# A change to a kernel

A Trainium2 kernel in Tile. Each change is traced through the code before it is run; then its result is given, and at the end why.

## The inputs

From the reference program:

~~~python
D_MODEL = 1024
BATCH = 1
SEQ = 512
DEPTH = 2
N_A_LAYERS = DEPTH // 2
N_B_LAYERS = DEPTH - N_A_LAYERS
D_FF = ((8 * D_MODEL // 3 + 255) // 256) * 256
N_FFN_PER_LAYER = 2
POOL_WINDOWS = (2, 4, 8, 16)
POOL_GROUPS = len(POOL_WINDOWS)
POOL_GROUP_DIM = D_MODEL // POOL_GROUPS
ATTN_GROUPS = ((128, 1), (512, 4), (2048, 16))
N_ATTN_GROUPS = len(ATTN_GROUPS)
HEAD_DIM = 64
HEADS_PER_GROUP = D_MODEL // (2 * HEAD_DIM)
QKV_WIDTH = N_ATTN_GROUPS * HEADS_PER_GROUP * HEAD_DIM
O_WIDTH = HEADS_PER_GROUP * HEAD_DIM
ROPE_THETA = 10000.0
N_NORMS_PER_LAYER = 6
RMS_EPS = 1e-6
NEG_BIG = -1e30
CTX_LEN = 256
GRID_W = 64
N_MIXERS = 4
GROUP_W = D_MODEL // N_MIXERS
D_MIX = GROUP_W * N_MIXERS
HG_DK = 64
HG_DV = 64
HG_HEADS = GROUP_W // HG_DV
HG_CHUNK = 64
GA_HEADS = GROUP_W // HEAD_DIM
GA_KV = GA_HEADS // 2
DF_V = 64
DF_QK = DF_V // 2
DF_HEADS = GROUP_W // DF_V
WN_HEADS = GROUP_W // HEAD_DIM
WN_KV = WN_HEADS // 2
WINDOW = 128
Q_BLOCK = 128
LN_EPS = 1e-5
def setup_inputs(seed=0):
    out = dict(first_inputs(seed))
    for name, value in second_inputs(seed + 1).items():
        if name != "x":
            out[name + "_2"] = value
    return out
def setup_inputs(seed=0):
    import zlib
    import numpy as np
    out = dict(_drawn_inputs(seed))
    spreads = {}
    factors = {'ctx_2': 8.0,
     'c_ctx_2': 4.564,
     'b_ada_2': 7.286,
     'hg_lb_logits_2': 8.0,
     'hg_norm_g_2': 8.0,
     'ga_q_norm_g_2': 8.0,
     'ga_k_norm_g_2': 8.0,
     'df_lambda_2': 8.0,
     'df_subln_g_2': 8.0,
     'wn_sink_2': 8.0}
    for name, (base, spread) in spreads.items():
        noise = np.random.default_rng([zlib.crc32(name.encode()), seed]).standard_normal(out[name].shape)
        drawn = base * np.exp(spread * noise) if base else spread * noise
        out[name] = __import__('jax').numpy.asarray(drawn.astype(out[name].dtype))
    for name, factor in factors.items():
        out[name] = (out[name] * factor).astype(out[name].dtype)
    return out
~~~

## The kernel

This version passes the check below. Parts that the changes do not touch are left out, as marked.

~~~python
import copy
import itertools
import math
from contextlib import ExitStack, contextmanager
import numpy as np
import concourse.bass as bass
import concourse.tile as tile
from concourse import mybir
F32 = mybir.dt.float32
F32R = mybir.dt.float32r
I32 = mybir.dt.int32
AF = mybir.ActivationFunctionType
# ... lines 13 to 15 left out
P = 128
S = 512
D = 1024
NK = D // P
DFF = 2816
# ... lines 21 to 30 stand in the diff
WINDOWS = (2, 4, 8, 16)
def f32(a):
    return a.bitcast(F32)
def constants():
    c = {}
    c["ident"] = np.eye(P, dtype=np.float32)
    c["mean"] = np.full((P, P), 1.0 / D, np.float32)
# ... lines 38 to 48 left out
    c["invc"] = inv.reshape(P, 64)
    freq = np.float32(10000.0) ** (-np.arange(0, 64, 2, dtype=np.float32) / np.float32(64))
    c["freq"] = np.broadcast_to(freq.astype(np.float32), (P, 32)).copy()
    t = np.arange(S)
    for dim in (64, 32):
# ... lines 54 to 59 left out
        put = lambda a: np.ascontiguousarray(a.reshape(NT, P, dim).transpose(1, 0, 2)).reshape(P, NT * dim)
# ... lines 61 to 72 left out
    c["diag"] = (s64 == t64).astype(np.float32)
    reset = np.ones((P, S), np.float32)
# ... lines 75 to 77 left out
class Kernel:
    def __init__(self, ctx, tc, I, C, out):
        self.ctx, self.tc, self.nc, self.I, self.C, self.out = ctx, tc, tc.nc, I, C, out
        e = ctx.enter_context
# ... lines 82 to 87 stand in the diff
        st = ExitStack()
        return st, st.enter_context(self.tc.tile_pool(name=name, bufs=1, space=PSUM, reuse_waits="tile"))
    def pg(self):
        return self.ps.tile([P, 2, 512], F32, tag="s", bufs=2, name=self.name("pg"))
    def bank(self):
        return self.ps.tile([P, 512], F32, tag="s", bufs=4, name=self.name("bank"))
    def pm(self, dt=F32):
        return self.ps.tile([P, 512], dt, tag="m", bufs=self.mbufs, name=self.name("pm"))
    def pv(self):
        return self.ps.tile([P, 512], F32, tag="v", bufs=1, name=self.name("pv"))
    def pn(self):
        return self.ps.tile([P, 512], F32, tag="n", bufs=1, name=self.name("pn"))
    def const(self, k, dt=F32, pool=None):
        a = self.C[k]
        t = (pool or self.cpool).tile(list(a.shape), dt, name="c_" + k, tag="c_" + k)
        self.nc.sync.dma_start(t, a)
        return t
    def columns(self, rows_list, pool=None, ps=None):
        nc = self.nc
        tot = sum(r.shape[0] for r in rows_list)
# ... lines 108 to 110 left out
        for r in rows_list:
            nc.sync.dma_start(t[o:o + r.shape[0], :], r)
            o += r.shape[0]
        ps = self.pm() if ps is None else ps
        nc.tensor.transpose(ps[:, :tot], t, self.ident[:tot, :tot])
        c = pool.tile([P, tot], F32, name=self.name("cols"), tag=self.name("colst"))
        nc.vector.tensor_copy(c, ps[:, :tot])
        return c
    def raw(self, parts, shape):
        t = self.wpool.tile(shape, F32, tag="wr", bufs=self.wbufs[0], name=self.name("wr"))
# ... lines 121 to 137 stand in the diff
            for k in range(a, b):
                self.mm3(out, (h[:, k - a, :], l[:, k - a, :]), xs[k], k == ks[0][0], k == ks[-1][1] - 1)
    def mm3(self, out, w, x, first, last):
# ... lines 141 to 147 stand in the diff
        e = self.c1.enter_context
        self.dp = e(tc.tile_pool(name="d", bufs=1, space=bass.MemoryType.DRAM, reuse_waits="tile"))
        self.hp = e(tc.tile_pool(name="h", bufs=1, reuse_waits="tile"))
        self.wpool = e(tc.tile_pool(name="w", bufs=1, reuse_waits="tile"))
        self.xp = e(tc.tile_pool(name="x", bufs=1, reuse_waits="tile"))
        self.cb = ExitStack()
        e = self.cb.enter_context
        self.fp = e(tc.tile_pool(name="f", bufs=1, reuse_waits="tile"))
        self.k1 = e(tc.tile_pool(name="c1", bufs=1, reuse_waits="tile"))
        self.pp = e(tc.tile_pool(name="p", bufs=1, reuse_waits="tile"))
        self.tp = e(tc.tile_pool(name="t", bufs=1, reuse_waits="tile"))
        self.psx, self.ps = self.psum("ps1")
        self.mbufs = 1
    def close1(self):
        self.cb.close()
        self.psx.close()
# ... lines 164 to 176 stand in the diff
        half = self.k1.tile([P, 96], F32, name="half")
        nc.vector.tensor_scalar(half, cols[:, :96], 0.5, None, ALU.mult)
        self.hgain = lambda l, n, k: half[:, (l * 6 + n) * NK + k:(l * 6 + n) * NK + k + 1]
        self.eps = self.cpool.tile([P, 1], F32, name="eps")
        nc.vector.memset(self.eps, RMS_EPS)
        self.lneps = self.cpool.tile([P, 1], F32, name="lneps")
# ... lines 183 to 199 stand in the diff
        nc = self.nc
        xh = self.xp.tile([P, S], F32R, tag=f"xh{k}", bufs=1, name=self.name("xh"))
# ... lines 202 to 207 stand in the diff
        ps = self.pm()
        n = 2 * NT if both else NT
# ... lines 210 to 227 stand in the diff
        nc.scalar.activation(R, ps, AF.Copy)
        return r, R
    def squares(self, tiles):
        nc = self.nc
        acc = None
        for k, t in enumerate(tiles):
            sq = self.tmp("sq", 2)
            nc.scalar.activation(sq, t, AF.Square)
            if acc is None:
                acc = sq
            elif k < NK - 1:
                nw = self.tmp("acc", 2)
                nc.gpsimd.tensor_tensor(nw, acc, sq, ALU.add)
                acc = nw
            else:
# ... lines 243 to 249 stand in the diff
            nc.vector.tensor_tensor(t, f[k], R, ALU.mult)
            nc.vector.scalar_tensor_tensor(self.h[k], t, gain(k), self.h[k], ALU.mult, ALU.add)
            if nextgain is not None:
                xs.append(self.operand(nextgain, k))
            else:
                xs.append(after(self.h[k], k))
        if nextgain is None:
# ... lines 257 to 262 stand in the diff
        elif k < NK - 1:
            nw = self.tmp("acc", 2)
            self.nc.vector.tensor_tensor(nw, self._acc, sq, ALU.add)
            self._acc = nw
        else:
            return self._acc, sq
    def ffn(self, xs, R, Wg, Wu, Wd):
# ... lines 270 to 272 left out
        facc = [None] * NK
        gu = self._gu(xs, R, Wg, Wu)
        done = 0
        stats = None
        for r, ks in enumerate(rounds):
# ... lines 278 to 280 left out
            for f in range(NK):
                out = self.bank()
                self.dot(out, Wd, f * P, self._ptiles, ks)
                if r == 0:
                    facc[f] = self.fp.tile([P, S], F32, tag=f"facc{f}", bufs=1, name=self.name("facc"))
                    nc.scalar.activation(facc[f], out, AF.Copy)
                else:
                    nc.vector.tensor_tensor(facc[f], out, facc[f], ALU.add)
                if r == len(rounds) - 1:
# ... lines 290 to 295 stand in the diff
        for f in range(NF):
            slot = [self.bank(), self.bank()]
            if f == 0:
                first = slot
                continue
            if f == 1:
                for a, b in ks:
                    for g in range(2):
                        for n, W in enumerate((Wg, Wu)):
                            h, l = self.chunk(W, a, b, g * P)
# ... lines 306 to 308 left out
            else:
                for n, W in enumerate((Wg, Wu)):
# ... lines 311 to 313 left out
    def _act(self, f, slot, R):
        nc = self.nc
        a, t, b = self.tmp("a", 3), self.tmp("a", 3), self.tmp("b")
# ... lines 317 to 322 left out
    def ptile(self, tag):
        return self.pp.tile([P, S], F32, tag=tag, bufs=7, name=self.name(tag))
    def split_p(self, src):
        nc = self.nc
        ph = self.pp.tile([P, S], F32R, tag="ph", bufs=7, name=self.name("ph"))
        pl = self.pp.tile([P, S], F32R, tag="pl", bufs=7, name=self.name("pl"))
# ... lines 329 to 335 stand in the diff
        for a, b in ks:
            for f in range(4):
                h, l = self.chunk(W, a, b, f * P)
                for k in range(a, b):
                    self.mm3(outs[f], (h[:, k - a, :], l[:, k - a, :]), xs[k], k == 0, k == n - 1)
        for f in range(4):
            evac(f, outs[f])
        for f in range(4, NK):
# ... lines 344 to 349 stand in the diff
        def ev_u(f, out):
            g = f // 2
            w = WINDOWS[g]
            u = self.tmp("b", 2, n=S + 16)
# ... lines 354 to 356 left out
            while sh < w:
                lo += sh
                nw = self.tmp("a", 3, n=S + 16)
                nc.vector.tensor_tensor(nw[:, lo:], cur[:, lo:], cur[:, lo - sh:S + 16 - sh], ALU.add)
                cur, sh = nw, sh * 2
            p = self.tmp("t")
            nc.vector.scalar_tensor_tensor(p, cur[:, 16:], 1.0 / w, u[:, 16:], ALU.mult, ALU.subtract)
            nc.vector.tensor_tensor(p[:, :16], cur[:, 16:32], self.invc[:, 16 * g:16 * g + 16], ALU.mult)
            nc.vector.tensor_tensor(p[:, :16], p[:, :16], u[:, 16:32], ALU.subtract)
            pt[f] = self.split_p(p)
        self.gemm_a(I["pool_w_in"][0], xs, ev_u)
        wg = I["pool_w_group"][0].rearrange("g (k p) c -> p (g k) c", p=P)
        ys = []
        for f in range(NK):
            g, j = f // 2, f % 2
            if j == 0:
                w = self.split_w(self.raw([((slice(None),) * 3, wg[:, 2 * g:2 * g + 2])], [P, 2, 256]))
            out = self.bank()
            for k in range(2):
                self.mm3(out, [a[:, k, j * P:(j + 1) * P] for a in w], pt[2 * g + k], k == 0, k == 1)
            yh = self.xp.tile([P, S], F32R, tag=f"xh{f}", bufs=1, name=self.name("yh"))
            yl = self.xp.tile([P, S], F32R, tag=f"xl{f}", bufs=1, name=self.name("yl"))
# ... lines 379 to 384 stand in the diff
        facc = []
        stats = []
        def ev(f, out):
            if len(ys) == NK:
                t = self.fp.tile([P, S], F32, tag=f"facc{f}", bufs=1, name=self.name("facc"))
            else:
                t = self.ptile(("ph", "pl")[f // 4])
            nc.vector.tensor_copy(t, out)
            facc.append(t)
# ... lines 394 to 400 stand in the diff
        freq = self.const("freq", pool=self.k1)
        pi = self.k1.tile([P, NT], I32, name="pos_i")
        nc.sync.dma_start(pi, self.I["positions"].rearrange("o (j p) -> p (o j)", p=P), allow_slow_non_contiguous=True)
        pos = self.k1.tile([P, NT], F32, name="pos_f")
        nc.vector.tensor_copy(pos, pi)
        ang = self.k1.tile([P, NT, 32], F32, name="ang")
        nc.vector.tensor_tensor(ang, pos[:, :, None].broadcast_to([P, NT, 32]), freq[:, None, :].broadcast_to([P, NT, 32]), ALU.mult)
        c1, c2 = 6.28125, 0.0019350051879882812
        c3 = 2 * math.pi - c1 - c2
        tabs = []
        for nm, turn in (("sin", 0.0), ("cos", 0.25)):
            t = self.tmp("a", 3, n=128).rearrange("p (j c) -> p j c", j=NT)
            nc.vector.tensor_scalar(t, ang, 1 / (2 * math.pi), turn, ALU.mult, ALU.add)
            ni = self.tmp("b", 2, I32, n=128).rearrange("p (j c) -> p j c", j=NT)
            nc.vector.tensor_copy(ni, t)
            n = self.tmp("a", 3, n=128).rearrange("p (j c) -> p j c", j=NT)
            nc.vector.tensor_copy(n, ni)
            r = self.tmp("t", 2, n=128).rearrange("p (j c) -> p j c", j=NT)
            nc.vector.scalar_tensor_tensor(r, n, -c1, ang, ALU.mult, ALU.add)
            nc.vector.scalar_tensor_tensor(r, n, -c2, r, ALU.mult, ALU.add)
            nc.vector.scalar_tensor_tensor(r, n, -c3, r, ALU.mult, ALU.add)
            if turn:
                nc.vector.tensor_scalar(r, r, turn * 2 * math.pi, None, ALU.add)
            nc.vector.tensor_scalar(r, r, 3.1415925, -3.1415925, ALU.min, ALU.max)
            o = self.k1.tile([P, NT, 32], F32, name=nm)
            nc.scalar.activation(o, r, AF.Sin)
            tabs.append(o)
        self.sin1, self.cos1 = tabs
    def rope_tables(self, R, scale, tile):
        tabs = []
        for src in self.turns:
            t = tile()
            self.nc.vector.scalar_tensor_tensor(t, src, scale, R, ALU.mult, ALU.mult)
            tabs.append(t)
        return tabs
    def turn_tables(self, tabs):
        nc = self.nc
        self.turns = []
        for src, sign in zip(tabs, (-1.0, 1.0)):
            ps = self.bank()
            for j in range(NT):
                row = self.tmp("b", 2, n=P).rearrange("p (h u d) -> p h u d", h=2, u=2)
                for u in range(2):
                    nc.vector.tensor_scalar(row[:, :, u], src[:, j, None, :].broadcast_to([P, 2, 32]), 1.0 if u else sign, None, ALU.mult)
                nc.tensor.transpose(ps[:, j * P:(j + 1) * P], row.rearrange("p h u d -> p (h u d)"), self.ident)
            t = self.k1.tile([P, S], F32, name=self.name("turn"))
            nc.scalar.activation(t, ps, AF.Copy)
            self.turns.append(t)
        self.turns.reverse()
    def rotated(self, ps, tabs, g, out):
        nc = self.nc
        c, s = tabs
        t1, t2 = self.tmp("a", 3), self.tmp("b")
# ... lines 454 to 460 left out
    def qkv_chunk(self, W, k, c0, *where):
        return self.split_w(self.raw([((slice(None), g), W[k * P:(k + 1) * P, g * 512 + c0:g * 512 + c0 + P]) for g in range(3)], [P, 3, P]).rearrange("p g c -> p (g c)"), *where)
    def gemm_qkv(self, W, c0, xs):
        outs = [self.bank()[:, :384] for _ in range(NT)]
        for k in range(NK):
            h, l = self.qkv_chunk(W, k, c0)
            for j in range(NT):
                out = outs[j]
                xh, xl = (t[:, j * P:(j + 1) * P] for t in xs[k])
                mm = self.nc.tensor.matmul
                mm(out, xh, h, start=k == 0, stop=False)
                mm(out, xh, l, start=False, stop=False)
                mm(out, xl, h, start=False, stop=k == NK - 1)
        return outs
    def turned(self, rows, g):
        ps = self.pm()
        for j in range(NT):
            self.nc.tensor.transpose(ps[:, j * P:(j + 1) * P], rows[j][:, g * P:(g + 1) * P], self.ident)
# ... lines 479 to 481 left out
    def shared_kv(self, xs, Rc, R):
        nc, I = self.nc, self.I
        self.kT = self.dp.tile([12, P, S], F32, name="kT_d", tag="kT_d")
        self.vd = self.dp.tile([4, S, 3, P], F32, name="v_d", tag="v_d")
        tabs = None
        for hp in range(4):
            outs = [self.bank() for _ in range(3)]
            for a, b in ((0, 4), (4, NK)):
                for g in range(3):
                    h, l = self.chunk(I["w_k"], a, b, g * 512 + hp * P)
                    for k in range(a, b):
                        self.mm3(outs[g], (h[:, k - a, :], l[:, k - a, :]), xs[k], k == 0, k == NK - 1)
            if tabs is None:
                tabs = self.rope_tables(R, -0.125, lambda: self.ptile("ph"))
            for g in range(3):
                t = self.tmp("t", 2)
# ... lines 498 to 500 left out
            for j in range(NT):
                v = self.ptile("pl")[:, :384]
                nc.scalar.activation(v, outs[j], AF.Copy, scale=Rc[:, j:j + 1])
                nc.sync.dma_start(self.vd[hp, j * P:(j + 1) * P].rearrange("p g c -> p (g c)"), v)
    def queries(self, hp, xs, qT):
        W = self.I["attn_w_q"][0]
        if hp == 0:
            outs = [self.bank() for _ in range(3)]
            for a, b in ((0, 4), (4, NK)):
                for g in (1, 2, 0):
                    h, l = self.chunk(W, a, b, g * 512)
                    for k in range(a, b):
                        self.mm3(outs[g], (h[:, k - a, :], l[:, k - a, :]), xs[k], k == 0, k == NK - 1)
        for g in (1, 2, 0):
            if hp:
                out = self.bank()
                for a, b in ((0, 4), (4, NK)):
                    h, l = self.chunk(W, a, b, g * 512 + hp * P)
# ... lines 519 to 523 left out
            t = self.qp.tile([P, S], F32, tag="q", bufs=6, name=self.name("q"))
# ... lines 525 to 527 left out
    def attention1(self, xs, R):
        nc, I = self.nc, self.I
# ... lines 530 to 532 left out
        od = self.dp.tile([4, S, 2, 66], F32, name="o_d", tag="o_d")
        lim = self.const("lim1", pool=self.qp)
        minus = self.qp.tile([P, 2 * NT], F32, name="minus")
        nc.vector.tensor_scalar(minus, R, -1.0, None, ALU.mult)
        self.rq = R, minus
        def loads(hp):
            ks, vs = [], []
            for g in range(3):
                t = self.pp.tile([P, S], F32, tag="ph", bufs=7, name=self.name("kT"))
                nc.sync.dma_start(t, self.kT[g * 4 + hp])
                ks.append(t)
                t = self.pp.tile([P, 4, P], F32, tag="pl", bufs=7, name=self.name("v"))
                nc.sync.dma_start(t, self.vd[hp, :, g].rearrange("(j p) c -> p j c" if g == 0 else "(p j) c -> p j c", p=P))
                vs.append(t)
# ... lines 547 to 555 left out
        for hp in range(4):
# ... lines 557 to 561 left out
            o12 = self.tmp("a", 3, n=528).rearrange("p (r h c) -> p r h c", r=4, h=2)
# ... lines 563 to 569 left out
            oc = self.tmp("a", 3, n=528).rearrange("p (r h c) -> p r h c", r=4, h=2)
            nc.sync.dma_start(oc.rearrange("p j h c -> p j (h c)"), od[hp].rearrange("(j p) h c -> p j (h c)", p=P))
            if merge:
                ot.append(merge())
# ... lines 574 to 577 left out
            o0 = self.qp.tile([P, S], F32, tag="o0", bufs=2, name=self.name("o0")).rearrange("p (j h d) -> p j h d", j=4, h=2)
# ... lines 579 to 582 left out
        ot.append(merge())
# ... lines 584 to 586 left out
    def _unit12(self, x, qT, kv, lim, out, o12):
        ks, vs = kv
        jobs = []
        for h in range(2):
            rows = slice(64 * h, 64 * h + 64)
            bank = self.bank()
            parts = []
            for u in range(2):
                c = slice((x + u) * P, (x + u + 1) * P)
                for g in (1, 2):
                    self.nc.tensor.matmul(bank[:, 256 * u + 128 * g - 128:256 * u + 128 * g], qT[g][rows, c], ks[g][rows, c], start=True, stop=True)
                parts.append((256 * u, 256 * u + 256, 0, [vs[g][:, x + u] for g in (1, 2)], x + u, o12[:, x + u, h, 64:65], o12[:, x + u, h, 65:66]))
            jobs.append((h, bank, parts, o12[:, x:x + 2, h, 64], slice(NT + x, NT + x + 2)))
        self._weigh1(jobs, lim, out)
    def _unit0(self, x, qT, kv, lim, out, s0):
        ks, vs = kv
        jobs = []
        for h in range(2):
            rows = slice(64 * h, 64 * h + 64)
            bank = self.bank()
            parts = []
            for u in range(2):
                y = x + u
                a = 0 if y else P
                self.nc.tensor.matmul(bank[:, 256 * u + a:256 * u + 256], qT[0][rows, y * P:(y + 1) * P], ks[0][rows, y * P - P + a:y * P + P], start=True, stop=True)
                parts.append((256 * u + a, 256 * u + 256, a, [vs[0][:, b] for b in range(max(0, y - 1), y + 1)], y, s0[:, 0, y, h:h + 1], s0[:, 1, y, h:h + 1]))
            jobs.append((h, bank, parts, s0[:, 0, x:x + 2, h], slice(x, x + 2)))
        self._weigh1(jobs, lim, out)
    def _weigh1(self, jobs, lim, out):
        nc = self.nc
        r, minus = self.rq
        for h, bank, parts, nms, ts in jobs:
            p = self.tmp(("sq", "acc")[h], 2)
            for lo, hi, a, vs, y, nm, den in parts:
                nc.vector.tensor_tensor_reduce(p[:, lo:hi], bank[:, lo:hi], lim[:, a:], 1.0, -NEG, ALU.add, ALU.min, nm)
# ... lines 622 to 627 left out
            for b in range(a // P, 4):
                nc.tensor.transpose(ps[:, b * P:(b + 1) * P], p[:, b * P:(b + 1) * P], self.ident)
            t = self.tmp("t", 2)
# ... lines 631 to 634 left out
            for lo, hi, _, vs, y, _, _ in parts:
# ... lines 636 to 638 left out
    def _merge1(self, hp, s0, o0, oc):
        nc = self.nc
        tt = nc.vector.tensor_tensor
        n, d0, d12 = (self.qp.tile([P, 4, 2], F32, tag="mg", bufs=6, name=self.name("mg")) for _ in range(3))
# ... lines 643 to 648 left out
        for t in (w0, w12):
            tt(t, t, self.rq[0][:, :NT, None].broadcast_to([P, NT, 2]), ALU.mult)
# ... lines 651 to 657 left out
        bc = lambda t: t.rearrange("p j h -> p (j h)")[:, :, None].broadcast_to([P, 8, 64])
# ... lines 659 to 663 left out
        ps = self.turned([o0[:, j].rearrange("p h d -> p (h d)") for j in range(NT)], 0)
        oh = self.fp.tile([P, S], F32R, tag=f"facc{2 * hp}", bufs=1, name=self.name("oh"))
        ol = self.fp.tile([P, S], F32R, tag=f"facc{2 * hp + 1}", bufs=1, name=self.name("ol"))
        nc.scalar.activation(oh, ps, AF.Copy)
        tt(ol, ps, f32(oh), ALU.subtract)
        return oh, ol
# ... lines 670 to 692 stand in the diff
        self.setup2(True)
        self.lm = Mixer(self, NT, self.xp, self.tp)
        self.lm.consts(0, self.k2)
        f, st = self.ffn(xs, R, *W(1, 1))
        self.lm.xs, _ = self.post(f, st, lambda k: hg(1, 5, k), None, lambda t, k: self.lm.modulated(t, k, self.tmp("sq", 2)))
    def shared2(self):
        d = lambda n, shape: self.dp.tile(shape, F32, name=n, tag=n)
        self.mod = d("mod_d", [2, 2, 3 * D])
        self.xd = d("x_d", [NT, P, D])
        self.cxd = d("cx_d", [2, P, D])
# ... lines 703 to 706 left out
    def context(self, start):
        K = copy.copy(self)
        st = ExitStack()
        pool = lambda n, **k: st.enter_context(self.tc.tile_pool(name=n, bufs=1, **k, reuse_waits="tile"))
        K.ps = pool("psc", space=PSUM)
# ... lines 712 to 714 left out
        K.wpool = st.enter_context(right("cw"))
        K.wbufs = (2, 2, 2)
        K.k2 = st.enter_context(right("ck"))
        last = self.tc.cur_priority
        n = itertools.count()
        raw = K.raw
        def paced(*a):
            f = np.interp(next(n), *zip(*PACE))
            if f <= 1:
                self.tc.cur_priority = int(start + f * (last - start))
            return raw(*a)
        K.raw = paced
# ... lines 727 to 737 left out
        self.tc.cur_priority = max(last, self.tc.cur_priority)
        st.close()
    def ada_setup(self):
        nc, I = self.nc, self.I
# ... lines 742 to 750 left out
    def ada_chunk(self, l, c, n=2):
        nc, I = self.nc, self.I
        sl = slice(c * 512, (c + 1) * 512)
        t = lambda tag, dt=F32: self.adap.tile([P, 512], dt, name=self.name(tag), tag=tag, bufs=2)
        acc = [t(f"acc{s}") for s in range(n)]
        for k in range(NK):
            w = self.raw([((slice(None),) * 2, I["w_ada_2"][l, k * P:(k + 1) * P, sl])], [P, 512])
            for s in range(n):
                cs = self.cs[:, s * NK + k:s * NK + k + 1]
                if k == 0:
                    nc.vector.tensor_scalar(acc[s], w, cs, None, ALU.mult)
                else:
                    nc.vector.scalar_tensor_tensor(acc[s], w, cs, acc[s], ALU.mult, ALU.add)
        ps = self.pm()
        h, l_ = t("acch", F32R), t("accl", F32R)
        for s in range(n):
            nc.scalar.activation(h, acc[s], AF.Copy)
            nc.vector.tensor_tensor(l_, acc[s], f32(h), ALU.subtract)
# ... lines 769 to 771 left out
        nc.sync.dma_start(o[:n], I["b_ada_2"][l:l + 1, sl].broadcast_to([n, 512]))
# ... lines 773 to 776 left out
        self.c2 = ExitStack()
        e = self.c2.enter_context
        self.ps = e(tc.tile_pool(name="ps2", bufs=1, space=PSUM, reuse_waits="tile"))
        self.mbufs = 2
    def setup2(self, latent):
        nc, I = self.nc, self.I
        if latent:
            self.cos64 = self.const2("cos64", [P, NT, 64])
            self.sin64 = self.const2("sin64", [P, NT, 64])
            self.cos32 = self.const2("cos32", [P, NT, 32])
            self.sin32 = self.const2("sin32", [P, NT, 32])
            self.wmask = self.const2("wmask", [P, 640])
        self.hmask = self.const2("hmask", [P, 6, 64], I32)
        self.reset = self.const2("reset", [P, S if latent else 256])
        self.identr = self.k2.tile([P, P], F32R, name="identr")
        nc.scalar.activation(self.identr, self.ident, AF.Copy)
# ... lines 793 to 811 left out
    def const2(self, k, shape, dt=F32):
        t = self.k2.tile(shape, dt, name="c_" + k)
        flat = t if len(shape) == 2 else t.rearrange("p a b -> p (a b)")
        self.nc.sync.dma_start(flat, self.C[k][:, :flat.shape[-1]])
        return t
    def block2(self):
        nc, I = self.nc, self.I
# ... lines 819 to 822 left out
        def keep():
            for j in range(NT):
                for c in range(2):
                    ps = self.pm()
                    for k in range(4):
                        nc.tensor.transpose(ps[:, k * P:(k + 1) * P], h[4 * c + k][:, j * P:(j + 1) * P], self.ident)
# ... lines 829 to 832 left out
        ytiles = lambda: [self.hp.tile([P, S], F32, tag=f"h{k}", bufs=1, name=self.name("y")) for k in range(NK)]
        ys = ytiles()
# ... lines 835 to 841 left out
class Mixer:
    ctx = False
    def __init__(self, K, nt, xp, tp):
        self.K, self.nc, self.I = K, K.nc, K.I
        self.nt, self.T = nt, nt * P
        self.xp, self.tp = xp, tp
    def t(self, shape, tag, bufs, dt=F32, pool=None):
        return (pool or self.tp).tile(shape, dt, tag=tag, bufs=bufs, name=self.K.name(tag))
    def small(self, n, tag="sm"):
        return self.tp.tile([P, n], F32, tag=tag + str(n), bufs=4, name=self.K.name(tag))
    def rs_small(self, ssum, n, scale, eps, tag="rs"):
        nc = self.nc
        ms, y, t = (self.t([P, n], tag + str(n), 4) for _ in range(3))
# ... lines 855 to 859 left out
        for _ in range(3):
# ... lines 861 to 864 left out
    def split2(self, src, hl, scale=1.0):
        nc = self.nc
        nc.scalar.activation(hl[0], src, AF.Copy, scale=scale)
        if scale == 1.0:
            nc.vector.tensor_tensor(hl[1], src, f32(hl[0]), ALU.subtract)
        else:
            nc.vector.scalar_tensor_tensor(hl[1], src, scale, f32(hl[0]), ALU.mult, ALU.subtract)
        return hl
    def consts(self, l, kp):
        nc, I, K = self.nc, self.I, self.K
        self.l = l
        self.L = L = {}
        def bc(name, src, n):
            t = self.t([P, n], name, 1, pool=kp)
            nc.sync.dma_start(t, src.broadcast_to([P, n]))
# ... lines 880 to 887 left out
        nc.vector.tensor_scalar(L["sub"], L["sub"], 0.5 * (1.0 - lam_init), None, ALU.mult)
        nc.vector.tensor_scalar(L["hn"], L["hn"], 0.25, None, ALU.mult)
# ... lines 890 to 892 left out
        if not self.ctx:
            for nm, g in (("q", qn), ("k", kn)):
                c = self.t([P, NT, 64], "gc" + nm, 1, pool=kp)
                s = self.t([P, NT, 64], "gs" + nm, 1, pool=kp)
                nc.vector.tensor_tensor(c, K.cos64, g[:, None, :].broadcast_to([P, NT, 64]), ALU.mult)
                for a in range(4):
                    b = a ^ 1
                    nc.vector.tensor_tensor(s[:, :, 16 * a:16 * a + 16], K.sin64[:, :, 16 * a:16 * a + 16],
                                            g[:, None, 16 * b:16 * b + 16].broadcast_to([P, NT, 16]), ALU.mult)
                L["t" + nm] = (c, s)
        dl = bc("dl", I["df_lambda_2"][l:l + 1].rearrange("o a b -> o (a b)"), 128)
# ... lines 904 to 915 left out
        ps = K.pm()
# ... lines 917 to 932 left out
    def modulated(self, src, k, t=None):
        nc, L, T = self.nc, self.L, self.T
        xh = self.t([P, T], f"xh{k}", 1, F32R, self.xp)
        xl = self.t([P, T], f"xl{k}", 1, F32R, self.xp)
        t = self.t([P, T], "qb", 2) if t is None else t
        nc.scalar.activation(t, src, AF.Identity, bias=L["shift"](k), scale=L["scale"](k))
        return self.split2(t, (xh, xl))
    def operand(self, rows):
        self.xs = []
# ... lines 942 to 951 left out
    def proj_t(self, W, pieces, xs=None):
        K, nt = self.K, self.nt
        xs = xs or self.xs
        n = sum(w for _, w in pieces)
        slots = [K.pg() for _ in range((nt + 1) // 2)]
        outs = [slots[j // 2][:, j % 2, :n] for j in range(nt)]
        mm = self.nc.tensor.matmul
        kk = K.wcap // n
        for kc in range(0, NK, kk):
# ... lines 961 to 965 left out
            for j in range(nt):
                for k in range(kc, kc + kk):
                    xh, xl = (t[:, j * P:(j + 1) * P] for t in xs[k])
# ... lines 969 to 972 left out
    def rot(self, dst, src, cos, sin, nh, hd, tmp):
        nc = self.nc
        halves = lambda t: t.rearrange("p h (a u x) -> p h a u x", a=2, u=2)
# ... lines 976 to 1022 left out
    def gqa_heads(self, outs, norm, qs, ks):
# ... lines 1024 to 1029 left out
        if norm:
            ss = self.t([P, nt * nh], "ssq", 2)
# ... lines 1032 to 1036 left out
        for j in range(nt):
            src = heads(outs[j][:, :nh * 64])
            if norm or not ctx:
                wk = self.t([P, nh, 64], "qa", 2)
                tmp = self.t([P, nh, 64], "qb", 2)
# ... lines 1042 to 1058 left out
        R = self.t([P, 4, P], "R", 1 if self.ctx else 2, F32R)
        self.stack(R, src, d, q, scale)
        self.turn(R, 4, dst, j)
    def diff_heads(self, outs, qs, ks):
        for j in range(self.nt):
            src = outs[j].rearrange("p (h d) -> p h d", d=32)
            row = self.t([P, 8, 32], "qa", 2)
            tmp = self.t([P, 8, 32], "qb", 2)
# ... lines 1067 to 1103 left out
    def gqa(self, pv, i, qs, ks, v, ys, masked=False):
# ... lines 1105 to 1136 left out
        nc.vector.tensor_tensor(es, self.L["sink"], nms, ALU.add)
# ... lines 1138 to 1146 left out
    def gated(self, o, j, ys, gain=None):
        nc = self.nc
        n = len(ys)
        ps = self.K.pm()
# ... lines 1151 to 1160 left out
        ps = []
# ... lines 1162 to 1168 left out
        self.pv(ps[0], [v(b) for b in range(n // P)], pv)
# ... lines 1170 to 1179 left out
    def diff_norm(self, ob, ys):
        nc, nt = self.nc, self.nt
        ss = self.t([P, nt * 4], "ssd", 2)
# ... lines 1183 to 1191 left out
    def h(self, tag, bufs, shape=None):
        return self.t(shape or [P, self.T], tag, bufs, pool=self.hg)
# ... lines 1194 to 1214 left out
    def hg_pre(self, W, hp, full):
        nc, K, T = self.nc, self.K, self.T
        bank = lambda: K.pg()[:, 0, :T]
# ... lines 1218 to 1235 left out
    def hg_products(self, L, R):
        T = self.T
        ps = self.K.pn()
# ... lines 1239 to 1244 left out
    def hg_states(self, b, fk, v, init):
        nc, T = self.nc, self.T
        NC = T // 64
        out = []
        last = self.at(b, 63, (T - 63, 2), (64, NC))
# ... lines 1250 to 1256 left out
        for d in range(2):
# ... lines 1258 to 1273 left out
            order = range(NC) if d == 0 else range(NC - 1, -1, -1)
# ... lines 1275 to 1283 left out
    def hg_pair(self, hp, pre, v, init, ys):
        nc, L, T, nt = self.nc, self.L, self.T, self.nt
        NC = T // 64
# ... lines 1287 to 1301 left out
        ps = self.K.pn()
# ... lines 1303 to 1319 left out
        ss = self.h("ss", 2, [P, n])
# ... lines 1321 to 1323 left out
        ps = self.K.pn()
        for j in range(nt):
            nc.tensor.transpose(ps[:, j * P:(j + 1) * P], flat[:, 2 * j:2 * j + 2].rearrange("p a d -> p (a d)"), self.K.ident)
        nc.vector.scalar_tensor_tensor(ys[hp], ps[:, :T], L["hn"], ys[hp], ALU.mult, ALU.mult)
# ... lines 1328 to 1342 left out
        slot = self.K.pg()
# ... lines 1344 to 1356 left out
    def run(self, ys, resid, sink, following=None, first=None):
        K, l, nt = self.K, self.l, self.nt
        W = self.I["w_in_2"][l]
# ... lines 1360 to 1398 left out
        def gqa_setup(n, place):
            c0 = (1024, 2304)[n]
# ... lines 1401 to 1414 left out
        D, Q = diff_units(), gqa_units()
# ... lines 1416 to 1438 left out
        with K.tc.tile_pool(name=K.name("fin"), bufs=1, reuse_waits="tile") as pool:
# ... lines 1440 to 1451 left out
    def output(self, ys, resid, sink, pool):
        nc, I, K, l, nt, T = self.nc, self.I, self.K, self.l, self.nt, self.T
        mm = nc.tensor.matmul
        W = I["w_out_2"][l]
# ... lines 1456 to 1459 left out
        stats = [self.t([P, 2, 6], "bn", 4) for _ in range(nt)]
        zs = [[self.t([P, 512], f"z{c}{j}", 1, pool=pool) for j in range(nt)] for c in range(2)]
        xt = [[self.t([P, T], f"x{u}{k}", 1, F32R, self.xp) for u in "hl"] for k in range(NK)]
        def part(ks, j, out, w, first, last):
            for k in ks:
                xh, xl = (t[:, j * P:(j + 1) * P] for t in xt[k])
# ... lines 1466 to 1485 left out
        wl = []
        def late(j):
# ... lines 1488 to 1510 left out
            mean, var = mv[:, 0:1], mv[:, 1:2]
# ... lines 1512 to 1543 left out
class Context(Mixer):
# ... lines 1545 to 1555 left out
        nc, K, I = self.nc, self.K, self.I
        full = l == 0
        W = I["w_in_2"][l]
# ... lines 1559 to 1591 left out
        ys = [self.t([P, 256], "y", 2, pool=self.xp) for _ in range(n)]
# ... lines 1593 to 1662 left out
        ps = [self.softmax(flat[:, 256 * c:256 * c + 256], den[:, c % 2, c // 2:c // 2 + 1], nms[:, c:c + 1], known=True) for c in range(4)]
# ... lines 1664 to 1681 left out
        ps = [self.softmax(flat[:, 256 * h:256 * h + 256], den[:, h:h + 1], nms[:, h:h + 1], known=True) for h in range(4)]
# ... lines 1683 to 1686 left out
    def finish(self):
        nc, I, K, l = self.nc, self.I, self.K, self.l
# ... lines 1689 to 1698 left out
        stats = [self.t([P, 2, 6], "bn", 2) for _ in range(2)]
# ... lines 1700 to 1751 left out
        return nc.dram_tensor(name, a.shape, _mybir.dt.from_np(a.dtype), kind="ExternalInput").ap()
    I = {name: give(f"in_{name}_dram", inputs[name]) for name in _INS}
# ... lines 1754 to 1759 left out
~~~

## The check

Each version is built for the chip and then run in the instruction-level simulator with its race detector on. The run must end, and the outputs must be finite and agree with the reference within bounds. A version can fail by a data race, a semaphore race, a deadlock, NaN or inf, wrong values, a read of memory that it has not written, or a refusal by the build. The simulator fills memory that was never written with NaN and refuses most reads of bytes that still belong to an earlier tile. Tile gives a tile its slot at its first write; tiles of one tag take their slots in the order in which the code first writes them, while other ready work may be reordered; a deadlock over slots is found when the kernel is built.

## Change 1, to the kernel above

~~~diff
--- before.py
+++ after.py
@@ -21,10 +21,11 @@
 NF = DFF // P
 NT = S // P
 DEPTH = 2
-SCHED = "P0 a R g G2 G0 ss D Q Q D D Q D Q sss R D D Q Q Q Q D D R b P1 D D Q Q Q Q D D R Q D Q D D Q sss Q D R w G4 N G6"
+SCHED = "R P0 a g G2 G0 D Q Q D s D Q D Q R D D Q Q Q Q D D R b P1 D Q D Q Q D Q D R Q D Q D D Q Q D R w G4 N G6"
 W_PLACE = 0
-PACE = ((0, 0), (25, 0.251), (50, 0.412), (150, 0.71), (229, 1))
-OUT_STEPS = (0, 2, 1, 0, 1, 1, 1, 1, 2, 2, 0, 0, 2, 1, 0, 2, 9)
+PACE = ((0, 0), (30, 0.237), (50, 0.412), (150, 0.71), (229, 1))
+OUT_STEPS = (0, 1, 1, 0, 1, 0, 1, 2, 3, 2, 0, 0, 2, 1, 0, 2, 9)
+IDLE = (4, 2, 8)
 RMS_EPS = 1e-6
 LN_EPS = 1e-5
 NEG = -1e30
@@ -82,6 +83,7 @@
         self.cpool = e(tc.tile_pool(name="const", bufs=1, reuse_waits="tile"))
         self.count = itertools.count()
         self.wcap, self.wbufs = 512, (4, 3, 3)
+        self.ready, self.coming = {}, []
     def name(self, s):
         return f"{s}_{next(self.count)}"
     def psum(self, name):
@@ -121,17 +123,37 @@
         for sl, src in parts:
             self.nc.sync.dma_start(t[sl], src)
         return t
-    def split_w(self, src, pool=None, bufs=None):
+    def split_w(self, src, home=None):
         shape = list(src.shape)
-        pool = pool or self.wpool
-        h = pool.tile(shape, F32R, tag="wh", bufs=bufs or self.wbufs[1], name=self.name("wh"))
-        l = pool.tile(shape, F32R, tag="wl", bufs=bufs or self.wbufs[2], name=self.name("wl"))
+        if home in (None, "w"):
+            h = self.wpool.tile(shape, F32R, tag="wh", bufs=self.wbufs[1], name=self.name("wh"))
+            l = self.wpool.tile(shape, F32R, tag="wl", bufs=self.wbufs[2], name=self.name("wl"))
+        else:
+            if home == "p":
+                h, l = (self.pp.tile([P, S], F32R, tag=t, bufs=7, name=self.name("wh")) for t in ("ph", "pl"))
+            else:
+                h, l = self.tmp("a", 3, F32R), self.tmp("b", 2, F32R)
+            h, l = (t.rearrange("p (k c) -> p k c", k=shape[1]) for t in (h, l))
         self.nc.scalar.activation(h, src, AF.Copy)
         self.nc.vector.tensor_tensor(l, src, f32(h), ALU.subtract)
         return h, l
-    def chunk(self, W, k0, k1, c0, n=P):
+    def chunk(self, W, k0, k1, c0, n=P, home=None):
+        key = W.tensor.name, W.offset, k0, k1, c0, n
+        if key in self.ready:
+            return self.ready.pop(key)
         src = W[k0 * P:k1 * P, c0:c0 + n].rearrange("(k p) c -> p k c", p=P)
-        return self.split_w(self.raw([((slice(None),) * 3, src)], [P, k1 - k0, n]))
+        hl = self.split_w(self.raw([((slice(None),) * 3, src)], [P, k1 - k0, n]), home=home)
+        if home:
+            self.ready[key] = hl
+        return hl
+    def ahead(self, homes, *chunks):
+        self.coming = list(zip(homes, chunks))
+    def bring(self, n):
+        for _ in range(min(n, len(self.coming))):
+            home, c = self.coming.pop(0)
+            self.chunk(*c, home=home)
+    def ffn_chunks(self, Wg, Wu, Wd):
+        return [(W, a, b, g * P) for a, b in ((0, 4), (4, 8)) for g in range(2) for W in (Wg, Wu)]
     def dot(self, out, W, c0, xs, ks):
         for a, b in ks:
             h, l = self.chunk(W, a, b, c0)
@@ -141,7 +163,7 @@
         mm = self.nc.tensor.matmul
         mm(out, w[0], x[0], start=first, stop=False)
         mm(out, w[0], x[1], start=False, stop=False)
-        mm(out, w[1], x[0], start=False, stop=last)
+        self.last_mm = mm(out, w[1], x[0], start=False, stop=last)
     def open1(self):
         tc = self.tc
         self.c1 = ExitStack()
@@ -164,13 +186,14 @@
     def setup1(self):
         nc, I = self.nc, self.I
         self.ident = self.const("ident")
-        self.mean = self.const("mean")
-        self.diag = self.const("diag")
-        self.invc = self.const("invc", pool=self.k1)
+        xs = [[self.fp.tile([P, 512], F32, tag=f"facc{4 * c + j}", bufs=1, name=self.name("xr")) for j in range(NT)] for c in range(2)]
+        load = lambda c: [nc.sync.dma_start(xs[c][j], I["x"][0, j * P:(j + 1) * P, c * 512:(c + 1) * 512]) for j in range(NT)]
+        load(0)
         rows = [I["norm_gain"].rearrange("l n (k p) -> (l n k) p", p=P),
                 I["pool_scale"].rearrange("l (k p) -> (l k) p", p=P),
                 I["kv_norm_gain"].rearrange("(k p) -> k p", p=P)]
         cols = self.columns(rows, ps=self.bank())
+        load(1)
         self.gain = lambda l, n, k: cols[:, (l * 6 + n) * NK + k:(l * 6 + n) * NK + k + 1]
         self.pscale = lambda k: cols[:, 96 + k:97 + k]
         self.kvgain = lambda k: cols[:, 104 + k:105 + k]
@@ -183,17 +206,15 @@
         nc.vector.memset(self.lneps, LN_EPS)
         self.h = []
         for c in range(2):
-            xs = []
-            for j in range(NT):
-                xs.append(self.raw([((slice(None),) * 2, I["x"][0, j * P:(j + 1) * P, c * 512:(c + 1) * 512])], [P, 512]))
             for k in range(4):
                 ps = self.bank()
                 for j in range(NT):
-                    nc.tensor.transpose(ps[:, j * P:(j + 1) * P], xs[j][:, k * P:(k + 1) * P], self.ident)
+                    nc.tensor.transpose(ps[:, j * P:(j + 1) * P], xs[c][j][:, k * P:(k + 1) * P], self.ident)
                 k_ = 4 * c + k
                 t = self.hp.tile([P, S], F32, tag=f"h{k_}", bufs=1, name=f"h{k_}")
                 nc.vector.tensor_copy(t, ps)
                 self.h.append(t)
+        self.mean = self.const("mean")
     def tmp(self, tag, bufs=2, dt=F32, n=S):
         return self.tp.tile([P, n], dt, tag=tag, bufs=bufs, name=self.name(tag))
     def operand(self, gain, k):
@@ -202,6 +223,7 @@
         xl = self.xp.tile([P, S], F32R, tag=f"xl{k}", bufs=1, name=self.name("xl"))
         nc.scalar.activation(xh, self.h[k], AF.Copy, scale=gain(k))
         nc.vector.scalar_tensor_tensor(xl, self.h[k], gain(k), f32(xh), ALU.mult, ALU.subtract)
+        self.last = xh, xl
         return xh, xl
     def rstd_col(self, acc, last, both=False):
         nc = self.nc
@@ -210,18 +232,21 @@
         for t in (acc, last):
             cols = [t[:, j * P:(j + 1) * P] for j in range(NT)] + [t.rearrange("p (a r) -> p r a", r=4)[:, j] for j in range(n - NT)]
             for j, c in enumerate(cols):
-                nc.tensor.matmul(ps[:, j:j + 1], c, self.mean[:, 0:1], start=t is acc and j == 0, stop=t is last and j == n - 1)
+                self.last_stat = nc.tensor.matmul(ps[:, j:j + 1], c, self.mean[:, 0:1], start=t is acc and j == 0, stop=t is last and j == n - 1)
         sd = self.tmp("sd", 2, n=n)
         nc.scalar.activation(sd, ps[:, :n], AF.Sqrt, bias=self.eps)
         r = self.tmp("Rc%d" % n, 4, n=n)
         nc.vector.reciprocal(r, sd)
         return r
-    def rstd(self, acc, last, copy=True):
-        nc = self.nc
+    def rstd(self, acc, last, copy=True, idle=(0, 0, 0)):
+        nc = self.nc
+        self.idle_work(idle[0], self.last_mm if idle[0] else None)
         r = self.rstd_col(acc, last)
+        self.idle_work(idle[1], self.last_stat)
         ps = self.pm()
         for j in range(NT):
-            nc.tensor.matmul(ps[:, j * P:(j + 1) * P], r[:, j:j + 1].broadcast_to([P, P]), self.ident, start=True, stop=True)
+            i = nc.tensor.matmul(ps[:, j * P:(j + 1) * P], r[:, j:j + 1].broadcast_to([P, P]), self.ident, start=True, stop=True)
+        self.idle_work(idle[2], i)
         if not copy:
             return r, ps
         R = self.tmp("R", 1)
@@ -243,7 +268,7 @@
                 return acc, sq
     def post(self, f, stats, gain, nextgain, after=None, columns=False):
         nc = self.nc
-        _, R = self.rstd(*stats, copy=False)
+        _, R = self.rstd(*stats, copy=False, idle=IDLE)
         xs = []
         for k in range(NK):
             t = self.tmp("t", 2)
@@ -257,6 +282,15 @@
             return xs, None
         sq = self.squares(self.h)
         return xs, self.rstd_col(*sq, both=True) if columns else self.rstd(*sq)
+    def idle_work(self, n, after):
+        if not n:
+            return
+        out = self.bank()
+        h, l = self.last
+        info = mybir.DependencyInfo(mybir.DependencyClass.NoSync, mybir.DependencyReason.DATA)
+        for _ in range(n):
+            i = self.nc.tensor.matmul(out, h[:, :P], l, start=True, stop=True)
+            self.tc.add_manual_dep(i.ins, after.ins.name, info, reason="order")
     def stat_step(self, k, sq):
         if k == 0:
             self._acc = sq
@@ -290,6 +324,8 @@
                     sq = self.tmp("sq", 2)
                     nc.scalar.activation(sq, facc[f], AF.Square)
                     stats = self.stat_step(f, sq)
+                    if f:
+                        self.bring(1)
         return facc, stats
     def _gu(self, xs, R, Wg, Wu):
         ks = [(0, 4), (4, 8)]
@@ -329,7 +365,7 @@
         nc.scalar.activation(ph, src, AF.Copy)
         nc.vector.tensor_tensor(pl, src, f32(ph), ALU.subtract)
         return ph, pl
-    def gemm_a(self, W, xs, evac):
+    def gemm_a(self, W, xs, evac, last=False):
         n = len(xs)
         ks = [(a, min(n, a + 4)) for a in range(0, n, 4)]
         outs = [self.bank() for _ in range(4)]
@@ -344,6 +380,8 @@
             out = self.bank()
             self.dot(out, W, f * P, xs, ks)
             evac(f, out)
+            if last:
+                self.bring(2)
     def pool_mixer(self, xs, R):
         nc, I = self.nc, self.I
         pt = {}
@@ -379,6 +417,7 @@
             nc.scalar.activation(yh, out, AF.Copy, scale=self.pscale(f))
             nc.vector.scalar_tensor_tensor(yl, out, self.pscale(f), f32(yh), ALU.mult, ALU.subtract)
             ys.append((yh, yl))
+        self.last = ys[-1]
         return self.mix_out(I["pool_w_out"][0], ys)
     def mix_out(self, W, ys):
         nc = self.nc
@@ -394,7 +433,7 @@
             sq = self.tmp("sq", 2)
             nc.scalar.activation(sq, t, AF.Square)
             stats.append(self.stat_step(f, sq))
-        self.gemm_a(W, ys, ev)
+        self.gemm_a(W, ys, ev, True)
         return facc, stats[-1]
     def rope1(self):
         nc = self.nc
@@ -670,23 +709,31 @@
     def block1(self):
         I = self.I
         g, hg = self.gain, self.hgain
-        self.rope1()
         xs = [self.operand(lambda k: g(0, 0, k), k) for k in range(NK)]
         _, R = self.rstd(*self.squares(self.h))
+        self.diag = self.const("diag")
+        self.invc = self.const("invc", pool=self.k1)
+        self.rope1()
         W = lambda l, n: (I["ffn_w_gate"][l, n], I["ffn_w_up"][l, n], I["ffn_w_down"][l, n])
         start = self.tc.cur_priority
+        halves = ((0, 4), (4, 8))
+        self.ahead("pptt", *[(I["pool_w_in"][0], a, b, n * P) for a, b in halves for n in range(4)])
         f, st = self.ffn(xs, R, *W(0, 0))
-        self.turn_tables((self.sin1, self.cos1))
         xs, (_, R) = self.post(f, st, lambda k: hg(0, 1, k), lambda k: g(0, 2, k))
+        self.ahead("ppppp", *self.ffn_chunks(*W(0, 1)))
         f, st = self.pool_mixer(xs, R)
         xs, (_, R) = self.post(f, st, lambda k: g(0, 3, k), lambda k: g(0, 4, k))
+        self.ahead("pptt", *[(I["w_k"], a, b, n * 512) for a, b in halves for n in range(3)])
+        self.turn_tables((self.sin1, self.cos1))
         f, st = self.ffn(xs, R, *W(0, 1))
         xs, (Rc, R) = self.post(f, st, lambda k: hg(0, 5, k), self.kvgain)
         self.shared_kv(xs, Rc, R)
         xs = [self.operand(lambda k: g(1, 0, k), k) for k in range(NK)]
+        self.ahead("pptt", *[(I["attn_w_q"][0], a, b, n * 512) for a, b in halves for n in range(3)])
         f, st = self.ffn(xs, R, *W(1, 0))
         xs, R = self.post(f, st, lambda k: hg(1, 1, k), lambda k: g(1, 2, k), columns=True)
         self.context(start)
+        self.ahead("", *self.ffn_chunks(*W(1, 1)))
         f, st = self.attention1(xs, R)
         xs, (_, R) = self.post(f, st, lambda k: g(1, 3, k), lambda k: g(1, 4, k))
         self.k2 = self.c1.enter_context(self.tc.tile_pool(name="c2", bufs=1, side="right", reuse_waits="tile"))
~~~

### Trace

1. Hunks in order.
- Constants: new `SCHED`, `PACE`, `OUT_STEPS`; new `IDLE = (4, 2, 8)`.
- `__init__`: `ready` dict and `coming` list.
- `split_w`: `pool, bufs` give way to `home` (tags wh/wl, ph/pl or a/b).
- `chunk`: a cache keyed by tensor, offset, range; new `ahead`, `bring`, `ffn_chunks`.
- `mm3`, `rstd_col`: keep instruction handles.
- `setup1`: x goes to facc0..7; `mean` last; `diag` and `invc` move to block1.
- `operand`, `pool_mixer`: set `self.last`.
- `rstd`, `post`, `idle_work`: filler matmuls into tag s banks.
- `ffn`: `bring(1)`; `gemm_a`: `bring(2)` when `last`.
- `block1`: `rope1` and `turn_tables` move; `ahead` calls appear.

2. Moved constants. Does anything read `mean`, `diag` or `invc` before its load? `mean` is first read in `rstd_col`, called from block1 after setup1. `invc` is read in `ev_u`, inside `pool_mixer`, and its load stands before the first ffn. No printed line between setup1 and the load reads `diag`. `rope1` reads `freq`, `positions` and its own temporaries. `turn_tables` reads `sin1`, `cos1` and `ident`; all exist by then. `self.turns` is consumed by `rope_tables`, first in `shared_kv`, after the new place.

3. x in facc. `facc{4 * c + j}` runs 0..3 for c=0 and 4..7 for c=1: eight separate one-slot tags, each [P,512] F32, the size that `facc` already has. `load(0)` writes four and `load(1)` four before the transposes read `xs[c][j]`. The next writer of those tags is ffn round 0, much later; the release waits for four transposes per tile. No cycle, and no bytes are added.

4. Keys for `pool_w_in`. `zip("pptt", ...)` keeps four: (0,4) at columns 0, 128, 256, 384. `gemm_a` asks `self.chunk(W, a, b, f * P)` for a=0, f=0..3, default n=128. Same name, offset and numbers, so all four hit and are popped. The homes' shape: [P,512] viewed with k=4, c=128, as `h[:, k - a, :]` expects. The key holds the offset, so layers of one tensor do not collide.

5. Could prefetch deadlock in ffn's last round? `bring(1)` runs at f=1..7, so four chunks come at f=1..4. The two "p" chunks need ph/pl slots, seven each, shared with `_ptiles`, which live until the dot of f=7. The round sizes are left out; take the worst case, all seven held. Then two raws stay in wr (four slots) with their splits waiting. The dots f=2..7 need one wr at a time in order: two remain. The "t" chunks use a (3) and b (2), whose earlier users are `_act` tiles, finished once the ptiles exist. So the dots reach f=7, the ptiles release, and the splits go on. Their wh/wl are not touched. No ring closes even in the worst case.

6. Do a/b homes survive until use? Both b slots are held by two chunks across `post`. `post` uses t, sq, acc, sd, Rc4, R and, with `columns=True`, Rc8: no a or b. With `turn_tables` in its old place, its `row = self.tmp("b", 2, n=P)` would have come after the b homes while they waited for pool_mixer; it now stands after pool_mixer, when pending chunks are "ppppp" only. In `gemm_a` of pool_w_in, the ready chunks are read in the a=0 pass, before `evac(f, outs[f])` takes u from b. PE does not wait for ev_u there. Ordered.

7. "ppppp". `gemm_a(..., True)` brings 2,2,1 at f=4,5,6. The pt tiles in ph/pl were read by the group matmuls before pool_w_out, so slots free up. The order of `ffn_chunks`: (0,4) g0 Wg, g0 Wu, g1 Wg, g1 Wu, then (4,8) g0 Wg, equal to `_gu` at f==1. Five held plus a ptile pair stay within seven, and the pops come before any P tile from `_act`. `mix_out` there writes facc, since `len(ys) == NK`.

8. `w_k`: first four are (0,4) columns 0, 512, 1024 and (4,8) column 0. `shared_kv` hp=0 asks exactly these before `rope_tables` takes ph and before the rotation takes a/b. `attn_w_q`: the same four; `queries` at hp==0 iterates g as (1,2,0), but lookup is by key, and all three outs are accumulated before any `rotated`. Do `loads` collide? Three ph and three pl per hp plus two chunks is five; a second load gives eight and merely waits for the q matmuls, which do not need it. The lines 547 to 555 and 557 to 561 that fix the exact order are left out. The context between uses its own wpool; its tp lines are left out.

9. `ahead("", ...)` makes an empty list, so `bring` in attention's `gemm_a` and in ffn(1,1) does nothing; important, since attention writes its `mix_out` outputs into ph/pl there.

10. Idle matmuls. Operands: `h[:, :P]` and `l`, both F32R in SBUF, from `self.last`; output 512 fp32, one bank, `start=True`. Is `self.last` still in its slot? At ffn's post it is xh7/xl7 from the preceding operand; after pool_mixer it is `ys[-1]`, same tags, set after its write; the next `operand(…, 7)` follows `rstd`. After attention the last operand is from post of ffn(1,0); attention's printed lines write oh/ol to fp, not xp. At ffn(1,1), `modulated` rewrites xh7 only inside the loop after rstd. All reads precede replacement.

11. Edge direction: `add_manual_dep(i.ins, after.ins.name, ...)`, the dependent first and the earlier instruction named. `last_mm`, `last_stat` and the last broadcast matmul `i` all exist and precede, on the same engine, so a NoSync edge is enough. Default idle (0,0,0) returns before `None` is touched. The bank has no reader; its slot frees after the last write. Four tag s slots: earlier banks are evacuated without needing these fillers, so no slot ring. Each `bank` is separate from pm, so the statistics group is not cleared: on the chip `first_mm` clears only its own bank, as the Trainium skill's PSUM page states.

12. `split_w` callers with `pool` or `bufs`: the only printed route is `qkv_chunk(..., *where)`, called without `where`. Others, if any, are left out.

13. SCHED. D and Q: old 16 and 16; new 4+4+4+4 = 16 each, four per block. R stays at five; P0, P1, a, b, g, G0, G2, G4, G6, w, N are all kept. `s` falls from eight to one, and R now comes first. `OUT_STEPS` sums to 25 before and after, 17 entries. The interpreter of the tokens (1416 to 1438) is left out, so whether `s` is a mandatory step cannot be seen. `PACE` abscissae still ascend.

14. Weighing: the prefetch cache, homes, moved constants and fillers close. The riskiest new access is the b-homed chunk held across `post`, closed by the a=0 pass in `gemm_a` and by the move of `turn_tables`. What remains open is the unseen meaning of `s` and of leading R, with a slot deadlock the likeliest form if it goes wrong. The forecast is a pass.

Verdict before the run: it passes the check (chance of passing: 80 in 100).

### Result

The version passed the check. It also gave the right result on a Trainium2 chip.

## Why change 1 passed

A near version deadlocked:

~~~text
DeadlockException: Deadlock detected!
Tile wh_703_3095 (needed by I-3097, InstActivation from kernel.py::137) is waiting for a slot of tag 'wh' of pool 'w' (bufs=3); all of that tag's slots are held by wh_675_3010, wh_687_3049, wh_699_3088.
Tile wr_722_3164 (needed by I-3165, InstDMACopy from kernel.py::124) is waiting for a slot of tag 'wr' of pool 'w' (bufs=4); all of that tag's slots are held by wr_702_3093, wr_705_3108, wr_714_3132, wr_717_3147.
Tile hn_5933_25635 (needed by I-25636, InstDMACopy from kernel.py::933) is waiting for a slot of tag 'hn' of pool 'c2' (bufs=1); all of that tag's slots are held by hn_4237_17882.
[cut]
~~~

From that version to this one (the hunks that bear on the fault; one other is left out):

~~~diff
--- before.py
+++ after.py
@@ -718,21 +718,21 @@
         start = self.tc.cur_priority
         halves = ((0, 4), (4, 8))
-        self.ahead("wwwpptt", *[(I["pool_w_in"][0], a, b, n * P) for a, b in halves for n in range(4)])
+        self.ahead("pptt", *[(I["pool_w_in"][0], a, b, n * P) for a, b in halves for n in range(4)])
         f, st = self.ffn(xs, R, *W(0, 0))
-        self.turn_tables((self.sin1, self.cos1))
         xs, (_, R) = self.post(f, st, lambda k: hg(0, 1, k), lambda k: g(0, 2, k))
-        self.ahead("wwwppppp", *self.ffn_chunks(*W(0, 1)))
+        self.ahead("ppppp", *self.ffn_chunks(*W(0, 1)))
         f, st = self.pool_mixer(xs, R)
         xs, (_, R) = self.post(f, st, lambda k: g(0, 3, k), lambda k: g(0, 4, k))
-        self.ahead("wwwppt", *[(I["w_k"], a, b, n * 512) for a, b in halves for n in range(3)])
+        self.ahead("pptt", *[(I["w_k"], a, b, n * 512) for a, b in halves for n in range(3)])
+        self.turn_tables((self.sin1, self.cos1))
         f, st = self.ffn(xs, R, *W(0, 1))
         xs, (Rc, R) = self.post(f, st, lambda k: hg(0, 5, k), self.kvgain)
         self.shared_kv(xs, Rc, R)
         xs = [self.operand(lambda k: g(1, 0, k), k) for k in range(NK)]
-        self.ahead("wwwppt", *[(I["attn_w_q"][0], a, b, n * 512) for a, b in halves for n in range(3)])
+        self.ahead("pptt", *[(I["attn_w_q"][0], a, b, n * 512) for a, b in halves for n in range(3)])
         f, st = self.ffn(xs, R, *W(1, 0))
         xs, R = self.post(f, st, lambda k: hg(1, 1, k), lambda k: g(1, 2, k), columns=True)
         self.context(start)
-        self.ahead("wwwppptt", *self.ffn_chunks(*W(1, 1)))
+        self.ahead("", *self.ffn_chunks(*W(1, 1)))
         f, st = self.attention1(xs, R)
         xs, (_, R) = self.post(f, st, lambda k: g(1, 3, k), lambda k: g(1, 4, k))
~~~

Prefetched chunks sit in slots until a later phase pops them, so they must not take every slot of a tag that the current phase still needs. The riskiest place is the last round of `ffn`: `bring(1)` follows each f from 1, while `self.dot(out, Wd, ...)` still splits weights through `wh` (bufs 3).

The near version shows the danger. Its lists begin with `"www"`, so the brings at f=1, 2 and 3 each leave a chunk in `wh` and `wl`. These are freed only by matmuls of the next GEMM, which come after the dots of f=4 to 7. The message fits: `wh_675`, `wh_687` and `wh_699` are evenly spaced by 12, and `wh_703` waits; likely it is the first Wd chunk of the next dot. Raws then fill all four `wr` slots, and `wr_722` waits. The `hn` line is likely a follow-on.

This version's lists name only `p` and `t`, or are empty. Its chunks go to `ph`/`pl` or `a`/`b`, so `wh` and `wl` keep rotating among the dots. The `b` homes fill both slots across `post`, which takes no `a` or `b`. `turn_tables`, which takes `b`, now stands after `pool_mixer`. Whether its old place alone would lock is not run.

The message shows that three tiles hold all three `wh` slots while a fourth waits, and the code's `bufs` gives the count. That each is held until its last reader is inferred from the order of the code.

The trace in hindsight. The forecast was right. Step 5 decided it: it filled the ph/pl slots in the worst case, found the dots still able to reach f=7, and noted of `wh`/`wl` that they are "not touched", which is exactly what the near version broke. Steps 6 to 9 closed the a/b homes, the key order and the empty list. Recounts agree: D and Q 16 each, R five, `s` eight to one, `OUT_STEPS` 25 over 17 entries, brings 2, 2, 1. Step 8 rested on the left-out lines of `attention1` and the context's pools, step 12 on unseen callers, step 13 on the unseen interpreter of `SCHED`. The pass settles those for this build, and the chip run gave the right result.

To carry over. When a change prefetches tiles into a rotating tag, count the slots left for the work that runs between the prefetch and its first reader; if that work uses the same tag and must finish first, at least one slot has to stay free.
